# A change to a kernel

A Trainium2 kernel in raw Bass. Each change is traced through the code before it is run; then its result is given, and at the end why.

## The inputs

From the reference program:

~~~python
D_MODEL = 2048
BATCH = 1
SEQ = 256
DEPTH = 2
EXPAND = 2
W_MIX = EXPAND * D_MODEL
W_CONV = W_MIX // 2
CONV_GROUPS = 16
CONV_WIDTH = 3
N_RET_HEADS = 8
W_RET = W_MIX - W_CONV
RET_DV = W_RET // N_RET_HEADS
RET_DK = RET_DV // 2
W_QK = N_RET_HEADS * RET_DK
RET_CHUNK = 128
ROPE_THETA = 10000.0
NORM_EPS = 1e-6
W_IN_SPLITS = (W_CONV, W_CONV, W_CONV, W_CONV, W_QK, W_QK, W_RET, W_RET)
W_IN_TOTAL = sum(W_IN_SPLITS)
kernel_name = "hybrid_shortconv_retention_parallel_heads"
_drawn_inputs = setup_inputs
def setup_inputs(seed: int = 0) -> dict:
    key = jax.random.key(seed)
    ks = jax.random.split(key, 12)
    f32 = jnp.float32
    x = jax.random.normal(ks[0], (BATCH, SEQ, D_MODEL), f32)
    c = jax.random.normal(ks[1], (BATCH, D_MODEL), f32)
    offset = jax.random.randint(ks[2], (BATCH, 1), 0, 1024, dtype=jnp.int32)
    positions = jnp.arange(SEQ, dtype=jnp.int32)[None, :] + offset
    norm_pre = 1.0 + 0.05 * jax.random.normal(ks[3], (DEPTH, D_MODEL), f32)
    norm_post = 1.0 + 0.05 * jax.random.normal(ks[4], (DEPTH, D_MODEL), f32)
    w_ada = 0.1 * D_MODEL ** -0.5 * jax.random.normal(ks[5], (DEPTH, D_MODEL, 3 * D_MODEL), f32)
    b_ada = 0.01 * jax.random.normal(ks[6], (DEPTH, 3 * D_MODEL), f32)
    w_in = D_MODEL ** -0.5 * jax.random.normal(ks[7], (DEPTH, D_MODEL, W_IN_TOTAL), f32)
    conv_w = CONV_WIDTH ** -0.5 * jax.random.normal(ks[8], (DEPTH, CONV_WIDTH, W_CONV), f32)
    gn_gain = 1.0 + 0.05 * jax.random.normal(ks[9], (DEPTH, W_RET), f32)
    w_out = W_MIX ** -0.5 * jax.random.normal(ks[10], (DEPTH, W_MIX, D_MODEL), f32)
    return {"x": x, "c": c, "positions": positions, "norm_pre": norm_pre, "norm_post": norm_post,
            "w_ada": w_ada, "b_ada": b_ada, "w_in": w_in, "conv_w": conv_w,
            "gn_gain": gn_gain, "w_out": w_out}
def setup_inputs(seed=0):
    import zlib
    import numpy as np
    out = dict(_drawn_inputs(seed))
    spreads = {}
    factors = {'norm_pre': 6.423, 'norm_post': 8.0, 'b_ada': 3.971, 'gn_gain': 200.0}
    for name, (base, spread) in spreads.items():
        noise = np.random.default_rng([zlib.crc32(name.encode()), seed]).standard_normal(out[name].shape)
        drawn = base * np.exp(spread * noise) if base else spread * noise
        out[name] = __import__('jax').numpy.asarray(drawn.astype(out[name].dtype))
    for name, factor in factors.items():
        out[name] = (out[name] * factor).astype(out[name].dtype)
    return out
~~~

## The kernel

This version passes the check below. Parts that the changes do not touch are left out, as marked.

~~~python
import math
from collections import namedtuple
from contextlib import ExitStack
from itertools import chain
import numpy as np
import concourse.bass as bass
from concourse import mybir
F32 = mybir.dt.float32
F32R = mybir.dt.float32r
I32 = mybir.dt.int32
ALU = mybir.AluOpType
ACT = mybir.ActivationFunctionType
P = 128
D = 2048
S = 256
LAYERS = 2
KT = D // P
NT = S // P
# ... lines 19 to 24 left out
EPS = 1e-6
# ... lines 26 to 29 left out
BLK = 512
TILES = BLK // P
CK = 4
GROUPS = KT // CK
TURNS = 4
NB = D // BLK
OUT_CH = 2 * D // (CK * P)
# ... lines 37 to 40 left out
BLOCKS = 7
# ... lines 42 to 45 left out
FRONT_GROUPS = ((0, 2), (2, 2), (4, 4), (8, 4), (12, 4))
# ... lines 47 to 49 left out
def chunk_table():
    table, q = [], 0
    for g, (k0, tiles) in enumerate(FRONT_GROUPS):
# ... lines 53 to 55 left out
        if g == EARLY_AFTER:
            for b in EARLY:
                table.append(Chunk(False, 0, 1, b, 0, q, True, True, 0, 2))
                q += 1
    for l in range(LAYERS):
        for j in range(1 if l == 0 else 0, TURNS):
            for b in range(BLOCKS):
                start = 1 if (l, j) == (0, 1) and b in EARLY else 0
                for g in range(start, GROUPS):
                    table.append(Chunk(False, l, j, b, g, q, g == start, g == GROUPS - 1, CK * g, 2))
                q += 1
        for nb in range(NB):
            for w in range(OUT_CH):
                table.append(Chunk(True, l, nb, 0, w, q, w == 0, w == OUT_CH - 1, CK * OUT_ORDER[w], 2))
            q += 1
    return table
CH = chunk_table()
AT_IN = {(c.l, c.j, c.b, c.g): n for n, c in enumerate(CH) if not c.out}
AT_OUT = {(c.l, c.j, c.g): n for n, c in enumerate(CH) if c.out}
FRONT = len(FRONT_GROUPS) * BLOCKS + len(EARLY)
HALVES = [sum(c.halves for c in CH[:n]) for n in range(len(CH) + 1)]
SPILL = 2
PART_NO, FIN_NO = {}, {}
for c in CH[:FRONT]:
# ... lines 80 to 82 left out
        FIN_NO[c.g, c.b] = len(FIN_NO) + 1
NEXT = AT_IN[1, 0, 0, 0]
BY_TILES = [(AT_OUT[l, NB - 1, OUT_CH - 2], AT_OUT[l, NB - 1, OUT_CH - 1]) for l in range(LAYERS)] + [(NEXT, NEXT + 1)]
# ... lines 86 to 98 stand in the diff
FRONT_BLOCKS = 2 * len(FRONT_GROUPS)
FRONT_VECTOR = {k: () for k in range(6)}
FRONT_VECTOR.update({6: (1, 3), 7: (1,), 8: (1, 3), 9: (1,)})
# ... lines 102 to 113 left out
Steps_at = namedtuple("Steps_at", "rope radd trq qkt v scores p inner stats sgr yn mult tr yrhi yrlo"
                      " gcopy cu back tap sg gate ymul trg yhi ylo")
USUAL = Steps_at(rope=5, radd=6, trq=6, qkt=8, v=9, scores=7, p=9, inner=9, stats=11, sgr=13, yn=13, mult=14,
                 tr=14, yrhi=16, yrlo=17, gcopy=17, cu=21, back=22, tap=(22, 24, 25), sg=25, gate=29,
                 ymul=30, trg=30, yhi=32, ylo=33)
FIRST = Steps_at(rope=2, radd=3, trq=4, qkt=6, v=3, scores=6, p=8, inner=9, stats=11, sgr=7, yn=13, mult=13,
# ... lines 120 to 128 left out
ADA = [(part, g) for g in range(GROUPS) for part in (1, 0)]
# ... lines 130 to 141 left out
    return sum(on_vector(*c) == on_vector(k, kc) for c in upto)
def front_last(k):
    return max(kc for m, kc in FRONT_CHUNKS if m == k and not on_vector(k, kc))
# ... lines 145 to 156 stand in the diff
RINGS = {True: [what for what in LOADS if what[0] == "front"], False: [what for what in LOADS if what[0] != "front"]}
PLACE = {what: i for ring in RINGS.values() for i, what in enumerate(ring)}
def stage_values():
    out = {}
    for ring in RINGS.values():
        at = [0] * SLOTS
        for i, (kind, n, kc) in enumerate(ring):
            at[i % SLOTS] += 32 if kind == "w" and not CH[n].out and CH[n].b == QK else 16
# ... lines 165 to 167 left out
def build(nc, x, c, positions, norm_pre, norm_post, w_ada, b_ada, w_in, conv_w, gn_gain, w_out,
          consts, decay, out):
    ctx = ExitStack()
    with ctx:
# ... lines 172 to 181 left out
        def sb(name, shape, dt=F32):
            return place(name, shape, dt)[0]
        def sem(name):
            return ctx.enter_context(nc.semaphore(name))
# ... lines 186 to 188 left out
        xt = sb("xt", [P, NT, D])
        stage = sb("stage", [P, SLOTS, CK, BLK])
        w_hi = sb("w_hi", [P, RING, 2, BLK], F32R)
        w_lo = sb("w_lo", [P, RING, 2, BLK], F32R)
        R1, R2, R3 = (sb(f"R{i}", [P, 4, S]) for i in (1, 2, 3))
        R4, at_r4 = place("R4", [P, 4, S])
        v_sb = sb("v_sb", [P, NT, BLK])
        dec = sb("dec", [P, 2, S])
        cos_t = sb("cos_t", [P, NT, HALF])
        sin_t = sb("sin_t", [P, NT, HALF])
        acc = sb("acc", [P, BLK])
        acc2 = sb("acc2", [P, BLK])
        diag = sb("diag", [P, NT, P])
        ident = sb("ident", [P, P + HALF])
        ones = sb("ones", [P, P])
        prm = sb("prm", [P, PRM])
        mod = sb("mod", [P, LAYERS, 2 * KT])
        ga = sb("ga", [P, LAYERS, KT])
        c_sum = sb("c_sum", [P, CK])
        c_silu = sb("c_silu", [P, KT])
        stats = sb("stats", [P, 4, 6])
        mv = sb("mv", [P, 4, 2])
# ... lines 211 to 217 stand in the diff
        pos_i = sb("pos_i", [P, NT], I32)
        pos_f = sb("pos_f", [P, NT])
        assert top[0] <= nc.sbuf_usable_end, top
        rows, _ = place("rows", [P, 2, D], F32, at_h)
        og, _ = place("og", [P, NT, D], F32, at_h + 4 * 2 * D)
        part, _ = place("part", [P, BLOCKS, NT, BLK], F32, at_yc)
        next_hi, _ = place("next_hi", [P, 2, 2, BLK], F32R, at_yr)
        next_lo, _ = place("next_lo", [P, 2, 2, BLK], F32R, at_yr + 4 * 4 * BLK)
        front_stage, _ = place("front_stage", [P, SLOTS - 1, CK, BLK], F32, at_yr)
        front_last_stage, _ = place("front_last_stage", [P, CK, BLK], F32, at_h + 4 * 2 * S * 3 * CK)
        early = [place(f"early{i}", [P, NT, BLK], F32, at)[0]
                 for i, at in enumerate((at_yr + 4 * 2 * S * 3 * CK, at_yr + 4 * 2 * S * (3 * CK + 2), at_yc + 4 * 2 * S * (3 * CK + 2)))]
        taps = [place(f"taps{j}", [P, CONV_K, BLK], F32, at_yr + 4 * 2 * S * 4 * (j + 1) + (0 if j else 4 * 2 * S * 4))[0]
                for j in range(TURNS - 1)]
        behind = [place(f"behind{j}", [P, 2, NT, BLK], F32, at_yc + 4 * 2 * S * 4 * j)[0] for j in range(TURNS)]
        behind_0, _ = place("behind_0", [P, 2, NT, BLK], F32, at_yr + 4 * 2 * S * 4)
        c_cols, _ = place("c_cols", [P, KT, COL], F32, at_r4)
        def wide(t):
            return t[:, :, :].rearrange("p a s -> p (a s)")
        def tok(t):
            return wide(t).rearrange("p (i n) -> p i n", i=NT)
        def psum(name):
            return ctx.enter_context(nc.psum_tensor(name, [P, NT, BLK], F32))
        Z = [psum("Z0"), psum("Z1")]
        A, B = psum("A"), psum("B")
# ... lines 243 to 253 left out
        s_pe = sem("half_chunks_multiplied")
        s_z = [sem(f"z_free{i}") for i in range(2)]
# ... lines 256 to 268 left out
        s_xsq = sem("x_squared")
        s_var = sem("variance_done")
        s_pow = sem("rstd_done")
# ... lines 272 to 274 left out
        s_tmp = sem("h_full")
        s_hhi = sem("h_hi_done")
        s_h = sem("h_split")
# ... lines 278 to 306 left out
        s_ym = sem("yconv_done")
        s_yhi = sem("yconv_hi_done")
        s_ylo = sem("yconv_split")
# ... lines 310 to 315 stand in the diff
        s_pd = sem("pool_step")
        block = ctx.enter_context(nc.Block())
        class Chain:
            def __init__(self, eng, s):
                self.eng, self.s, self.n = eng, s, 0
            def then(self, ins):
                ins.then_inc(self.s, 1)
                self.n += 1
            def wait(self):
                self.eng.wait_ge(self.s, self.n)
# ... lines 326 to 329 left out
        def z_free(q):
            return s_z[q % 2], (q - FRONT) // 2 + 1
        def block_no(t, b):
            return CH[AT_IN[t // TURNS, t % TURNS, b, GROUPS - 1]].q
        def taken(t, b):
# ... lines 335 to 338 left out
            return z_free(block_no(t, b))
        def fin(b):
            return FIN_NO[LAST_GROUP, b]
        def front_tile(k, kc):
            i = PLACE["front", k, kc] % SLOTS
            cols = P * FRONT_GROUPS[k // 2][1]
# ... lines 345 to 347 left out
        def front_rows_of(k, kc):
            rows = CK * CK // FRONT_GROUPS[k // 2][1]
# ... lines 350 to 368 left out
        def gate_buf(t):
            return part[:, GB, :, :] if t == 0 else tok(R2)
        def sgr_buf(t):
            return part[:, GR, :, :] if t == 0 else tok(R2)
        def yn_buf(t):
            return part[:, QK, :, :] if t == 0 else tok(R1)
        def p_buf(t):
            at = part[:, VV, :, :].rearrange("p a s -> p (a s)") if t < 2 else wide(R4)
# ... lines 377 to 379 left out
        def tap_row(t, k):
            row = taps[t % TURNS][:, k, :] if t % TURNS < TURNS - 1 else v_sb[:, k, :] if k < 2 else acc2[:, :]
            return row.rearrange("p (o f) -> p o f", o=1).broadcast_to([P, NT, BLK])
        def gate_bank(t):
            return four(B if t == 0 else A)
        def w_bufs(n, h):
            if n == NEXT:
# ... lines 387 to 389 left out
        def w_free(n, h):
            if n == NEXT:
                return HALVES[AT_OUT[0, NB - 1, OUT_ORDER.index(GROUPS + 1)] + 1]
# ... lines 393 to 395 left out
            return HALVES[m] + k + 1
        def unit_tiles(half):
            return range(4) if half is None else range(2 * half, 2 * half + 2)
        def tokens(i):
# ... lines 400 to 405 stand in the diff
        def _(sp):
            def rows_of(w, kc):
                return w[kc * CK * P:(kc + 1) * CK * P, :].rearrange("(a p) n -> p a n", p=P)
            for i in range(NT):
                sp.dma_start(xt[:, i, :], x[0, i * P:(i + 1) * P, :]).then_inc(s_x, 16)
            for what in LOADS:
# ... lines 412 to 414 left out
                if i >= SLOTS:
                    was, m, k = ring[i - SLOTS]
                    if was == "w":
                        sp.wait_ge(s_lo, HALVES[m + 1])
                    elif was == "front":
# ... lines 420 to 424 left out
                if kind == "front":
                    k0, tiles = FRONT_GROUPS[n // 2]
                    at, rows_ = front_rows_of(n, kc)
                    col = (1 - n % 2) * D + k0 * P
                    src = w_ada[0, at * P:(at + rows_) * P, col:col + tiles * P].rearrange("(a p) n -> p a n", p=P)
                    sp.dma_start(front_tile(n, kc)[0], src).then_inc(s_fstage[slot], 16)
                elif kind == "ada":
                    part_, g = ADA[n]
                    col = part_ * D + g * BLK
                    sp.dma_start(dst, rows_of(w_ada[1, :, :], kc)[:, :, col:col + BLK]).then_inc(s_stage[slot], 16)
# ... lines 435 to 438 left out
                else:
# ... lines 440 to 443 left out
                    else:
# ... lines 445 to 451 left out
                        else:
                            col = BLOCK_COL[ch.b] + ch.j * BLK
                            sp.dma_start(dst[:, 0:tiles, :], src[:, :, col:col + BLK]).then_inc(s_stage[slot], 16)
# ... lines 455 to 460 left out
            for i in range(NT):
                for piece in range(2):
                    sp.wait_ge(s_xn, 4 + 2 * i + piece + 1)
                    cols = slice(piece * D // 2, (piece + 1) * D // 2)
                    sp.dma_start(out[0, i * P:(i + 1) * P, cols], xt[:, i, cols]).then_inc(s_out, 16)
            sp.wait_ge(s_out, 16 * 2 * NT)
        @block.scalar
        def _(act):
            N = nc.scalar
            def cast(n, h):
                if h == 0:
                    act.wait_ge(s_stage[slot_of(n)], STAGED["w", n, 0])
                if w_free(n, h):
                    act.wait_ge(s_pe, w_free(n, h))
                N.copy(w_bufs(n, h)[0], stage[:, slot_of(n), 2 * h:2 * h + 2, :]).then_inc(s_hi, 1)
            def h_unit(l, g, half, i):
                group = g if l else max(m for m, (k0, _) in enumerate(FRONT_GROUPS) if k0 <= 4 * g + 2 * half)
                act.wait_ge(s_ga, len(FRONT_GROUPS) * l + group + 1)
                act.wait_ge(s_xt, COLUMN[l, group, i] + 1)
                if GROUPS * l + g >= 2:
                    before = GROUPS * l + g - 2
                    act.wait_ge(s_h, group_units(before // GROUPS, before % GROUPS))
                for t in unit_tiles(half):
                    k = 4 * g + t
                    src = xt_bank(l, g)[:, :, t * P:(t + 1) * P]
                    dst = tmp_buf(g)[:, t, :].rearrange("p (i n) -> p i n", i=NT)
                    if i is not None:
                        src, dst = src[:, i, :], dst[:, i, :]
                    ins = N.activation(dst, src, ACT.Identity, bias=mod[:, l, k:k + 1], scale=ga[:, l, k:k + 1])
                ins.then_inc(s_tmp, 1)
                if l == 0:
                    act.wait_ge(s_tmp, UNIT[l, g, half, i] + 1)
                    k = unit_tiles(half)
                    N.copy(H[:, CK * g + k.start:CK * g + k.stop, 0:S], tmp_buf(g)[:, k.start:k.stop, :])\
                        .then_inc(s_hhi, 1)
            def h_full(l, k0, tiles):
                for k in range(k0, k0 + tiles, 2):
                    h_unit(l, k // 4, k % 4 // 2, None)
            def x_scaled(g):
                if g == 0:
                    act.wait_ge(s_pow, 1)
                else:
                    act.wait_ge(s_xt, COLUMN[0, g - 1, None] + 1)
                k0, tiles = FRONT_GROUPS[g]
                for i in range(NT):
                    ins = N.activation(v_sb[:, i, 0:P * tiles], xt[:, i, P * k0:P * (k0 + tiles)], ACT.Copy,
                                       scale=rs2[:, NT + i:NT + i + 1])
                ins.then_inc(s_xs, 1)
            def square(l, nb, i):
                if i == 0:
                    act.wait_ge(s_o0, NB * l + nb + 1)
                else:
                    act.wait_ge(s_pe, HALVES[AT_OUT[l, nb, OUT_CH - 1] + 1])
                if l + nb:
                    act.wait_ge(s_sq, 2 * (NB * l + nb - 1) + i + 1)
                zz = Z[CH[AT_OUT[l, nb, 0]].q % 2]
                N.activation(tok(R3)[:, i, :], zz[:, i, :], ACT.Square,
                             accum_out=ssq[:, i, nb:nb + 1]).then_inc(s_sq, 1)
# ... lines 519 to 530 stand in the diff
                act.dma_start(R1[48 * l:48 * l + 48, 0, 0:P], b_ada[l, :].rearrange("(r q) -> r q", q=P))\
                    .then_inc(s_par, 16)
                act.dma_start(R1[16 * l:16 * l + 16, 1, 0:P], norm_pre[l, :].rearrange("(r q) -> r q", q=P))\
                    .then_inc(s_par, 16)
                act.dma_start(R1[32 + 16 * l:48 + 16 * l, 1, 0:P], gn_gain[l, :].rearrange("(r q) -> r q", q=P))\
                    .then_inc(s_par, 16)
                act.dma_start(R1[48 * l:48 * l + 48, 2, 0:P],
                              conv_w[l, :, :].rearrange("k (r q) -> (k r) q", q=P)).then_inc(s_par, 16)
            for i in range(NT):
                act.dma_start(pos_i[:, i:i + 1], positions[0, i * P:(i + 1) * P].rearrange("(p o) -> p o", o=1))\
                    .then_inc(s_pos, 16)
# ... lines 542 to 548 stand in the diff
            N.activation(c_silu[:, :], prm[:, PRM_C:PRM_C + KT], ACT.Silu).then_inc(s_cs, 1)
            x_scaled(0)
            cast(0, 0)
            h_full(0, *FRONT_GROUPS[0])
            for n, ch in enumerate(CH):
                if n:
                    cast(n, 0)
                if 0 <= n - SPILL < FRONT and CH[n - SPILL].g == 0:
                    was = CH[n - SPILL]
                    act.wait_ge(s_pe, HALVES[n - SPILL + 1])
                    N.copy(early[EARLY.index(was.b)][:, :, :] if was.j else part[:, was.b, :, :], Z[was.q % 2][:, :, :])\
                        .then_inc(s_part, 1)
                if n < FRONT and ch.j == 0 and ch.b == 0 and ch.g < LAST_GROUP:
                    x_scaled(ch.g + 1)
                if n == AT_IN[0, 0, 0, 2]:
                    act.wait_ge(s_ang, 1)
# ... lines 565 to 572 stand in the diff
                    act.wait_ge(s_pe, HALVES[AT_OUT[ch.l, 0, 0]])
                    gate_bias = b_ada[ch.l, 2 * D:3 * D]
                    act.dma_start(rows[:, 0, :], gate_bias.partition_broadcast(P)).then_inc(s_rows, 16)
# ... lines 576 to 593 stand in the diff
                        act.wait_ge(s_trq, t + 1)
                        if t == 0:
                            act.wait_ge(s_h, group_units(0, GROUPS - 1))
                        else:
                            act.wait_ge(*taken(t - 1, GB))
                        N.copy(R3[:, :, :], four(B)).then_inc(s_qkt, 1)
                    if s == at.v and t > 0:
# ... lines 601 to 604 left out
                        N.copy(v_sb[:, :, :], z_of(t, VV)).then_inc(taken(t, VV)[0], 1)
                    if s == at.sgr:
# ... lines 607 to 611 left out
                        N.activation(sgr_buf(t), z_of(t, GR), ACT.Silu).then_inc(taken(t, GR)[0], 1)
                    if s == at.yn:
                        act.wait_ge(s_rs, t + 1)
                        act.wait_ge(s_trq, t + 1)
                        for q in range(4):
                            h, i = divmod(q, 2)
                            ins = N.activation(yn_buf(t)[:, i, h * DV:(h + 1) * DV], B[:, h, i * DV:(i + 1) * DV],
# ... lines 619 to 637 left out
                    if s == at.gcopy and t > 0:
                        act.wait_ge(*z_done(t, GC))
                        act.wait_ge(s_sc, t + 1)
                        N.copy(gc_buf(t), z_of(t, GC)).then_inc(taken(t, GC)[0], 1)
# ... lines 642 to 651 left out
                    if s == at.sg:
# ... lines 653 to 657 left out
                        N.activation(sg_buf(t), z_of(t, GG), ACT.Silu).then_inc(taken(t, GG)[0], 1)
                    if s == at.yhi:
                        act.wait_ge(s_trg, t + 1)
                        N.copy(YC[:, 4 * (t % TURNS):4 * (t % TURNS) + 4, 0:S], gate_bank(t)).then_inc(s_yhi, 1)
            squares(1, NB - 1)
        @block.vector
        def _(dve):
            V = nc.vector
            me = Chain(dve, s_vd)
            def low(n, h):
                hi, lo = w_bufs(n, h)
                dve.wait_ge(s_hi, HALVES[n] + h + 1)
                V.tensor_tensor(lo, stage[:, slot_of(n), 2 * h:2 * h + 2, :], hi.bitcast(F32), ALU.subtract)\
                    .then_inc(s_lo, 1)
            def ada_chunk(what, kc, count):
# ... lines 673 to 681 left out
                for a in range(CK):
# ... lines 683 to 686 left out
                    else:
                        ins = V.scalar_tensor_tensor(acc[:, :], w, c_silu[:, k:k + 1], acc[:, :],
                                                     ALU.mult, ALU.add)
                    if a < CK - 1:
                        me.then(ins)
                        me.wait()
                    else:
                        ins.then_inc(s_adac, 1)
            def mods(k, l, part_, k0, tiles, bank):
                dve.wait_ge(s_sum, k + 1)
                cols = slice(part_ * KT + k0, part_ * KT + k0 + tiles)
                me.then(V.tensor_reduce(c_sum[:, 0:tiles], bank[:, 0:P * tiles].rearrange("p (t r) -> p t r", r=P),
                                        mybir.AxisListType.X, ALU.add))
                me.wait()
                V.tensor_tensor(mod[:, l, cols], c_sum[:, 0:tiles],
                                prm[:, PRM_B + 48 * l + cols.start:PRM_B + 48 * l + cols.stop], ALU.add)\
                    .then_inc(s_mod, 1)
            def gains(l, k0, tiles, count):
                dve.wait_ge(s_mod, count)
                V.scalar_tensor_tensor(ga[:, l, k0:k0 + tiles], mod[:, l, KT + k0:KT + k0 + tiles], 1.0,
                                       prm[:, PRM_PRE + KT * l + k0:PRM_PRE + KT * l + k0 + tiles],
                                       ALU.add, ALU.mult).then_inc(s_ga, 1)
            def h_split(l, g, half, i=None):
                k, lo = unit_tiles(half), tokens(i)
                tmp = tmp_buf(g)[:, k.start:k.stop, lo]
                k, hi = slice(4 * g + k.start, 4 * g + k.stop), slice(S + lo.start, S + lo.stop)
                unit = UNIT[l, g, half, i]
                if l:
                    dve.wait_ge(s_tmp, unit + 1)
                    V.tensor_copy(H[:, k, lo], tmp).then_inc(s_hhi, 1)
                dve.wait_ge(s_hhi, unit + 1)
                V.tensor_tensor(H[:, k, hi], tmp, H[:, k, lo].bitcast(F32), ALU.subtract).then_inc(s_h, 1)
            def variance(src, col):
                var = var2[:, col:col + 1]
                me.then(V.tensor_reduce(var, src, mybir.AxisListType.X, ALU.add))
                me.wait()
                V.tensor_scalar(var, var, 1.0 / D, EPS, ALU.mult, ALU.add).then_inc(s_var, 1)
            def diagonal(i):
                V.tensor_scalar(diag[:, i, :], ident[:, 0:P], rs2[:, NT + i:NT + i + 1], None, ALU.mult)\
                    .then_inc(s_diag, 1)
            def gated(l, nb, i):
# ... lines 728 to 743 stand in the diff
                variance(ssq[:, i, :], i)
                gated(l, NB - 1, i)
# ... lines 746 to 761 stand in the diff
                    dve.wait_ge(s_taps, 16 * CONV_K * (t + 1))
                    dve.wait_ge(s_in, t + 1)
                    if t:
                        dve.wait_ge(s_trg, t)
                    dve.wait_ge(*taken(t, UU))
                    me.then(V.tensor_tensor(tok(R4), cu_buf(t), row, ALU.mult))
# ... lines 768 to 770 left out
                me.then(V.tensor_tensor(at_, at_, row, ALU.mult))
                me.wait()
                ins = V.tensor_tensor(tok(R4), tok(R4), at_, ALU.add)
                if n_back == CONV_K - 1:
                    ins.then_inc(s_cv, 1)
                else:
                    me.then(ins)
            def front_rows(k, kc):
                tile, sem_, value = front_tile(k, kc)
                at, rows_ = front_rows_of(k, kc)
                sums = front_acc(k)[:, 0:P * FRONT_GROUPS[k // 2][1]]
# ... lines 782 to 785 left out
                for a in range(rows_):
                    c_a = c_silu[:, at + a:at + a + 1]
                    if (kc, a) == (first, 0):
                        ins = V.tensor_scalar(sums, tile[:, a, :], c_a, None, ALU.mult)
                    else:
                        me.wait()
                        ins = V.scalar_tensor_tensor(sums, tile[:, a, :], c_a, sums, ALU.mult, ALU.add)
                    me.then(ins)
                me.wait()
                dve.sem_inc(s_fv, 1)
            def front_row(k):
                cols = slice(0, P * FRONT_GROUPS[k // 2][1])
                dve.wait_ge(s_front, front_done(k, front_last(k)))
                if not FRONT_VECTOR[k]:
                    if k > 1:
                        dve.wait_ge(s_sum, k - 1)
                    V.tensor_copy(front_acc(k)[:, cols], A[:, k % 2, cols]).then_inc(s_row, 1)
                else:
                    V.tensor_tensor(front_acc(k)[:, cols], A[:, k % 2, cols], front_acc(k)[:, cols], ALU.add)\
# ... lines 805 to 809 left out
            def front_split(g):
                k0, tiles = FRONT_GROUPS[g]
                for k in range(k0, k0 + tiles, 2):
                    h_split(0, k // 4, k % 4 // 2)
            V.memset(ones[:, :], 1.0).then_inc(s_ones, 1)
            V.memset(c_cols[:, :, :], 0.0).then_inc(s_ones, 1)
            for i, (col, n) in enumerate(((PRM_PRE, 80), (PRM_B, 96), (PRM_CW, 96))):
                dve.wait_ge(s_tp, i + 1)
# ... lines 818 to 824 stand in the diff
            front_mods(1)
            low(0, 0)
# ... lines 827 to 832 stand in the diff
                    was = CH[n - SPILL]
                    dve.wait_ge(s_pe, HALVES[n - SPILL + 1])
                    if was.g == 1:
# ... lines 836 to 838 left out
                    dst = v_sb[:, :, :] if (was.g, was.b) == (LAST_GROUP, VV) else part[:, was.b, :, :]
                    V.tensor_tensor(dst, Z[was.q % 2][:, :, :], part[:, was.b, :, :], ALU.add).then_inc(s_fin, 1)
                for b in EARLY:
                    last = AT_IN[0, 1, b, GROUPS - 1]
                    if n == last + SPILL:
                        dve.wait_ge(s_pe, HALVES[last + 1])
                        dve.wait_ge(s_part, PART_NO[1, b])
# ... lines 846 to 872 stand in the diff
                    front_row(FRONT_ROW[n])
                if n in FRONT_H:
                    front_split(FRONT_H[n])
# ... lines 876 to 878 left out
                if ch.l == 1 and not ch.out and ch.j == 0 and ch.b == QK and ch.g > 1:
                    for half in range(2):
                        h_split(1, ch.g, half)
# ... lines 882 to 891 left out
                if ch.out and ch.g in GATE_CHUNKS:
                    kc = GATE_CHUNKS.index(ch.g)
                    ada_chunk(("gate", NB * ch.l + ch.j, kc), kc, ada_seen)
                    ada_seen += 1
# ... lines 896 to 901 stand in the diff
                    at, s = steps(t), n - base(t)
                    if s == at.rope:
                        every = [tab[:, :, :].rearrange("p i (o f) -> p i o f", o=1).broadcast_to([P, NT, 8, HALF])
                                 for tab in (cos_t, sin_t)]
                        z = z_of(t, QK).rearrange("p i (o f) -> p i o f", f=HALF)
                        r1, r2 = (tok(r).rearrange("p i (o f) -> p i o f", f=HALF) for r in (R1, R2))
                        if t == 0:
                            dve.wait_ge(s_tab, 1)
                            dve.wait_ge(s_fin, fin(QK))
                            dve.wait_ge(s_h, group_units(0, GROUPS - 1))
# ... lines 912 to 914 left out
                        V.tensor_tensor(r1, z, every[0], ALU.mult)
                        V.tensor_tensor(r2, z, every[1], ALU.mult).then_inc(taken(t, QK)[0], 1)
                    if s == at.radd:
                        r1, r2 = (wide(r).rearrange("p (o e f) -> p o e f", e=2, f=HALF) for r in (R1, R2))
                        dve.wait_ge(*taken(t, QK))
                        V.tensor_tensor(r1[:, :, 0, :], r1[:, :, 0, :], r2[:, :, 1, :], ALU.subtract)
                        V.tensor_tensor(r1[:, :, 1, :], r1[:, :, 1, :], r2[:, :, 0, :], ALU.add).then_inc(s_rope, 1)
                    if s == at.p:
# ... lines 923 to 926 left out
                        for h in range(2):
                            V.tensor_tensor(p_buf(t)[:, h, 0:S], A[:, h, 0:S], dec[:, h, :], ALU.mult)
                            ins = V.tensor_tensor(p_buf(t)[:, h, S:S + P], A[:, h, S:S + P], dec[:, h, 0:P], ALU.mult)
                        ins.then_inc(s_p, 1)
                    if s == at.stats:
# ... lines 932 to 934 left out
                        me.wait()
# ... lines 936 to 940 left out
                    if s == at.mult:
                        dve.wait_ge(s_yn, t + 1)
                        dve.wait_ge(*taken(t, GR))
                        V.tensor_tensor(yn_buf(t), yn_buf(t), sgr_buf(t), ALU.mult).then_inc(s_mult, 1)
                    if s == at.yrlo:
                        dve.wait_ge(s_yrhi, t + 1)
                        for e in range(TILES):
                            k = 4 * (t % TURNS) + e
                            gain = prm[:, PRM_GN + KT * (t // TURNS) + k:PRM_GN + KT * (t // TURNS) + k + 1]
                            ins = V.scalar_tensor_tensor(YR[:, k, S:2 * S], four(A)[:, e, :], gain,
                                                         YR[:, k, 0:S].bitcast(F32), ALU.mult, ALU.subtract)
                        ins.then_inc(s_yrlo, 1)
                    if s == at.cu:
# ... lines 954 to 958 left out
                        V.tensor_tensor(cu_buf(t), z_of(t, UU), gc_buf(t), ALU.mult).then_inc(taken(t, UU)[0], 1)
# ... lines 960 to 962 left out
                    if s == at.gate:
# ... lines 964 to 969 left out
                        V.tensor_tensor(gate_buf(t), z_of(t, GB), sg_buf(t), ALU.mult).then_inc(taken(t, GB)[0], 1)
                    if s == at.ymul:
                        dve.wait_ge(*taken(t, GB))
                        dve.wait_ge(s_cv, t + 1)
                        V.tensor_tensor(tok(R4), gate_buf(t), tok(R4), ALU.mult).then_inc(s_ym, 1)
# ... lines 975 to 984 left out
        def _(pool):
            G = nc.gpsimd
            me = Chain(pool, s_pd)
            def step(ins):
                me.then(ins)
                me.wait()
            def rstd(k, cols):
                pool.wait_ge(s_var, k)
                G.tensor_tensor(rs2[:, cols], var2[:, cols], mhalf[:, cols], ALU.pow).then_inc(s_pow, 1)
# ... lines 994 to 1023 left out
            def zeros(t):
# ... lines 1025 to 1028 left out
                me.wait()
# ... lines 1030 to 1032 left out
            for t in range(ALL_TURNS):
# ... lines 1034 to 1039 left out
                me.wait()
                me.then(G.tensor_tensor(rs4[:, :], rs4[:, :], mhalf[:, :], ALU.pow))
                me.then(G.tensor_scalar(nb4[:, :], mv[:, :, 0], -1.0, None, ALU.mult))
                me.wait()
                G.tensor_tensor(nb4[:, :], nb4[:, :], rs4[:, :], ALU.mult).then_inc(s_rs, 1)
# ... lines 1045 to 1051 left out
        def _(pe):
            T = nc.tensor
            I = ident[:, 0:P]
            def z_wait(n):
# ... lines 1056 to 1058 left out
                was = CH[ch.q - 2]
                if ch.q - 2 < FRONT and was.g == 0:
                    pe.wait_ge(s_part, PART_NO[was.j, was.b])
                elif ch.q - 2 < FRONT:
                    pe.wait_ge(s_fin, FIN_NO[was.g, was.b])
                else:
                    pe.wait_ge(*z_free(ch.q - 2))
            def products(n, h, i):
                ch = CH[n]
                z = Z[ch.q % 2]
# ... lines 1069 to 1081 left out
                if i == 0 and ch.out and ch.last and h == 1:
                    ins.then_inc(s_o0, 1)
                if i == NT - 1:
                    ins.then_inc(s_pe, 1)
            def by_tiles(pair):
                z_wait(pair[0])
# ... lines 1088 to 1103 stand in the diff
            def front_chunk(k, kc):
                tile, sem_, value = front_tile(k, kc)
                at, rows_ = front_rows_of(k, kc)
# ... lines 1107 to 1115 left out
            def bridge(dst, times):
                for _ in range(times):
                    T.matmul(dst[:, 0:2 * P], I, prm[:, 0:2 * P], start=True, stop=True)
# ... lines 1119 to 1133 left out
            def x_columns(l, g, tile=None):
                for i in range(NT) if tile is None else (tile,):
                    for k in range(CK * g, CK * g + CK):
                        t = k % 4
                        ins = T.matmul(xt_bank(l, g)[:, i, t * P:(t + 1) * P], xt[:, i, k * P:(k + 1) * P],
                                       diag[:, i, :], start=True, stop=True)
                ins.then_inc(s_xt, 1)
# ... lines 1141 to 1146 left out
            for i, n in enumerate((80, 96, 96)):
                src = (1, 0, 2)[i]
                T.transpose((Z[0], Z[0], Z[1])[i][:, i % 2, 0:n], R1[0:n, src, 0:P], ident[0:n, 0:n]).then_inc(s_tp, 1)
# ... lines 1150 to 1154 left out
                    if k == 0:
                        front_columns(0)
            bridge(Z[0][:, 0, :], 8)
# ... lines 1158 to 1169 stand in the diff
                if n not in chain(*BY_TILES):
                    z_wait(n)
                    for h in range(ch.halves):
                        if not ch.out and ch.b == QK and ch.j == 0:
                            k = ch.k0 + 2 * h
                            pe.wait_ge(s_h, UNIT[ch.l, k // 4, k % 4 // 2, None] + 1)
# ... lines 1176 to 1178 left out
                        pe.wait_ge(s_lo, HALVES[n] + h + 1)
# ... lines 1180 to 1184 left out
                if n < FRONT and ch.j == 0 and ch.g < LAST_GROUP:
                    if ch.b == 1:
                        pe.wait_ge(s_tmp, FRONT_GROUPS[ch.g + 1][0] // 2)
# ... lines 1188 to 1190 left out
                if n == NEXT + 1:
                    pe.wait_ge(s_tmp, group_units(1, 1))
                    x_columns(1, 3)
# ... lines 1194 to 1205 left out
                if ch.out and ch.g == GATE_SUM:
# ... lines 1207 to 1211 left out
                    T.matmul(B[:, 0, :], ones[:, :], acc[:, :], start=True, stop=True).then_inc(s_gsum, 1)
                for t in turn_of(n):
                    at, s = steps(t), n - base(t)
                    if s == at.trq:
                        pe.wait_ge(s_rope, t + 1)
                        if t == 0:
                            pe.wait_ge(s_tmp, group_units(0, GROUPS - 1))
# ... lines 1219 to 1222 left out
                        if t == TURNS:
                            pe.wait_ge(s_tmp, group_units(1, GROUPS - 1))
                        turned(four(B), tok(R1)).then_inc(s_trq, 1)
# ... lines 1226 to 1255 left out
                    if s == at.trg:
# ... lines 1257 to 1259 left out
                        turned(gate_bank(t), tok(R4)).then_inc(s_trg, 1)
# ... lines 1261 to 1271 left out
def kernel(**inputs):
# ... lines 1273 to 1276 left out
    for name in _INS:
        a = np.ascontiguousarray(inputs[name])
        arrays[f"in_{name}"] = a
        args.append(nc.dram_tensor(f"in_{name}", a.shape, mybir.dt.from_np(a.dtype), kind="ExternalInput").ap())
    for name, a in zip(("consts", "decay"), constants()):
        arrays[name] = a
        args.append(nc.dram_tensor(name, a.shape, F32, kind="ExternalInput").ap())
    args.append(nc.dram_tensor("out", (1, S, D), F32, kind="ExternalOutput").ap())
# ... lines 1285 to 1287 left out
~~~

## The check

Each version is built for the chip and then run in the instruction-level simulator with its race detector on. The run must end, and the outputs must be finite and agree with the reference within bounds. A version can fail by a data race, a semaphore race, a deadlock, NaN or inf, wrong values, a read of memory that it has not written, or a refusal by the build. The simulator fills memory that was never written with NaN and refuses most reads of bytes that still belong to an earlier tile.

## Change 1, to the kernel above

~~~diff
--- before.py
+++ after.py
@@ -86,13 +86,12 @@
 IN_RING = [(n, h) for n, c in enumerate(CH) if n != NEXT for h in range(c.halves)]
 RING_NO = {nh: u for u, nh in enumerate(IN_RING)}
 UNITS = [(0, g, half, None) for g in range(GROUPS) for half in range(2)]
-UNITS += [(1, g, None, i) for i in range(NT) for g in range(2)]
+UNITS += [(1, g, half, i) for i in range(NT) for g in range(2) for half in range(2)]
 UNITS += [(1, g, half, None) for g in range(2, GROUPS) for half in range(2)]
 UNIT = {u: k for k, u in enumerate(UNITS)}
 COLUMNS = [(0, g, None) for g in range(len(FRONT_GROUPS))]
-COLUMNS += [(1, g, i) for i in range(NT) for g in range(3)] + [(1, 3, None)]
+COLUMNS += [(1, g, i) for i in range(NT) for g in range(2)] + [(1, g, None) for g in (2, 3)]
 COLUMN = {u: k for k, u in enumerate(COLUMNS)}
-COLUMN[1, 2, None] = COLUMN[1, 2, NT - 1]
 FRONT_CHUNKS = [(2 * g + part, kc) for g, (_, tiles) in enumerate(FRONT_GROUPS) for part in range(2)
                 for kc in range(tiles)]
 FRONT_FIRST = 2 * FRONT_GROUPS[0][1]
@@ -145,12 +144,12 @@
 def load_table():
     table = [("front", k, kc) for k, kc in FRONT_CHUNKS[:FRONT_FIRST]]
     for n, c in enumerate(CH):
+        table.append(("w", n, 0))
         for m, at in enumerate(ADA_CHUNKS):
             if n in at:
                 table.append(("ada", m, at.index(n)))
         if c.out and c.g in GATE_CHUNKS:
             table.append(("gate", NB * c.l + c.j, GATE_CHUNKS.index(c.g)))
-        table.append(("w", n, 0))
         table += [("front", k, kc) for k, kc in front_loaded(n)]
     return table
 LOADS = load_table()
@@ -211,7 +210,11 @@
         rs4 = sb("rs4", [P, 4])
         nb4 = sb("nb4", [P, 4])
         ssq = sb("ssq", [P, NT, NB])
-        xsq = sb("xsq", [P, NT, 2])
+        xsq = sb("xsq", [P, NT])
+        x_floor = sb("x_floor", [P, NT])
+        ogsq = sb("ogsq", [P, NT, NB])
+        xog = sb("xog", [P, NT, NB])
+        terms = sb("terms", [P, NT, 2])
         var2 = sb("var2", [P, 2 * NT])
         rs2 = sb("rs2", [P, 2 * NT])
         mhalf = sb("mhalf", [P, 4])
@@ -310,6 +313,8 @@
         s_o0 = sem("out_first_tile")
         s_sq = sem("o_squared")
         s_og = sem("o_gated")
+        s_ogsq = sem("gated_o_squared")
+        s_cross = sem("x_times_gated_o_summed")
         s_xn = sem("x_new")
         s_out = sem("out_stored")
         s_vd = sem("vector_step")
@@ -400,6 +405,10 @@
             return slice(0, S) if i is None else slice(i * P, (i + 1) * P)
         def group_units(l, g):
             return max(k for k, u in enumerate(UNITS) if u[0:2] == (l, g)) + 1
+        def og_no(l, nb, i):
+            if l == 0:
+                return NT * nb + i + 1
+            return NT * NB + nb + 1
         def tmp_buf(g):
             return (R1, R3)[g % 2]
         @block.sync
@@ -519,12 +528,12 @@
             def squares(l, nb):
                 for i in range(NT):
                     square(l, nb, i)
-            def x_squares(i):
-                for piece in range(2):
-                    act.wait_ge(s_xn, 2 * i + piece + 1)
-                    junk = wide((R2, R4)[piece]) if i == 0 else part[:, piece, :, :].rearrange("p a s -> p (a s)")
-                    N.activation(junk, xt[:, i, piece * D // 2:(piece + 1) * D // 2], ACT.Square,
-                                 accum_out=xsq[:, i, piece:piece + 1]).then_inc(s_xsq, 1)
+            def og_square(nb, i):
+                act.wait_ge(s_og, og_no(0, nb, i))
+                if nb + i:
+                    act.wait_ge(s_ogsq, NT * nb + i)
+                N.activation(wide(R4)[:, 0:BLK], og[:, i, nb * BLK:(nb + 1) * BLK], ACT.Square,
+                             accum_out=ogsq[:, i, nb:nb + 1]).then_inc(s_ogsq, 1)
             act.dma_start(ident[:, :], consts).then_inc(s_par, 16)
             act.dma_start(R1[64:80, 1, 0:P], c[0, :].rearrange("(r q) -> r q", q=P)).then_inc(s_par, 16)
             for l in range(LAYERS):
@@ -542,7 +551,7 @@
             act.wait_ge(s_x, 32)
             for i in range(NT):
                 N.activation(part[:, 2 * i:2 * i + 2, :, :].rearrange("p a b c -> p (a b c)"), xt[:, i, :], ACT.Square,
-                             accum_out=xsq[:, i, 0:1]).then_inc(s_xsq, 1)
+                             accum_out=xsq[:, i:i + 1]).then_inc(s_xsq, 1)
             act.wait_ge(s_prm, 2)
             act.wait_ge(s_ones, 2)
             N.activation(c_cols[:, :, 0], prm[:, PRM_C:PRM_C + KT], ACT.Silu).then_inc(s_cs, 1)
@@ -565,8 +574,10 @@
                     N.activation(sin_t[:, :, :], wide(R2)[:, 0:NT * HALF], ACT.Sin).then_inc(s_sin, 1)
                     N.activation(cos_t[:, :, :], wide(R2)[:, 0:NT * HALF], ACT.Sin, scale=0.5).then_inc(s_sin, 1)
                 if n == NEXT + 1:
-                    x_squares(0)
                     square(0, NB - 1, 1)
+                    h_unit(1, 0, 0, 0)
+                    og_square(NB - 1, 1)
+                    h_unit(1, 0, 1, 0)
                 if ch.halves > 1:
                     cast(n, 1)
                 if ch.out and ch.j == 0 and ch.g == 2:
@@ -576,18 +587,22 @@
                     act.dma_start(rows[:, 1, :], norm_post[ch.l, :].partition_broadcast(P)).then_inc(s_rows, 16)
                 if n == NEXT:
                     square(0, NB - 1, 0)
+                    og_square(NB - 1, 0)
                 if n == NEXT + 1:
+                    for half in range(2):
+                        h_unit(1, 1, half, 0)
                     for g in range(2):
-                        h_unit(1, g, None, 0)
-                    x_squares(1)
-                    for g in range(2):
-                        h_unit(1, g, None, 1)
+                        for half in range(2):
+                            h_unit(1, g, half, 1)
                 if n in FRONT_H:
                     h_full(0, *FRONT_GROUPS[FRONT_H[n]])
                 if ch.l == 1 and not ch.out and ch.j == 0 and ch.b == QK and ch.g > 1:
                     h_full(1, CK * ch.g, CK)
                 if ch.out and ch.g == 1 and ch.j > 0:
                     squares(ch.l, ch.j - 1)
+                if ch.out and ch.g == 3 and ch.j > 0 and ch.l == 0:
+                    for i in range(NT):
+                        og_square(ch.j - 1, i)
                 for t in turn_of(n):
                     at, s = steps(t), n - base(t)
                     if s == at.qkt:
@@ -728,16 +743,45 @@
                 zz = Z[CH[AT_OUT[l, nb, 0]].q % 2]
                 if i == 0:
                     dve.wait_ge(s_gp, NB * l + nb + 1)
-                dve.wait_ge(s_sq, 2 * (NB * l + nb) + i + 1)
-                V.tensor_tensor(og[:, i, nb * BLK:(nb + 1) * BLK], zz[:, i, :], wide(R1)[:, 0:BLK], ALU.mult)\
-                    .then_inc(s_og if i == 0 else z_free(CH[AT_OUT[l, nb, 0]].q)[0], 1)
+                if l == 0 and nb == NB - 1:
+                    dve.wait_ge(*((s_o0, NB) if i == 0 else (s_pe, HALVES[AT_OUT[0, nb, OUT_CH - 1] + 1])))
+                else:
+                    dve.wait_ge(s_sq, 2 * (NB * l + nb) + i + 1)
+                V.tensor_tensor(og[:, i, nb * BLK:(nb + 1) * BLK], zz[:, i, :], wide(R2)[:, 0:BLK], ALU.mult)\
+                    .then_inc(s_og if l == 0 or i == 0 else z_free(CH[AT_OUT[l, nb, 0]].q)[0], 1)
+            def cross(nb, i):
+                cols = slice(nb * BLK, (nb + 1) * BLK)
+                dve.wait_ge(s_og, og_no(0, nb, i))
+                if i:
+                    dve.wait_ge(s_cross, nb + 1)
+                elif nb:
+                    dve.wait_ge(*z_free(CH[AT_OUT[0, nb - 1, 0]].q))
+                V.tensor_tensor_reduce(wide(R4)[:, BLK:2 * BLK], og[:, i, cols], xt[:, i, cols], 2.0, 0.0,
+                                       ALU.mult, ALU.add, xog[:, i, nb:nb + 1])\
+                    .then_inc(*((s_cross, 1) if i == 0 else (z_free(CH[AT_OUT[0, nb, 0]].q)[0], 1)))
+            def x_variance(i):
+                sums = [terms[:, i, k:k + 1] for k in range(2)]
+                if i == 0:
+                    dve.wait_ge(s_cross, NB)
+                else:
+                    dve.wait_ge(*z_free(CH[AT_OUT[0, NB - 1, 0]].q))
+                me.then(V.tensor_reduce(sums[0], xog[:, i, :], mybir.AxisListType.X, ALU.add))
+                dve.wait_ge(s_ogsq, NT * (NB - 1) + i + 1)
+                me.then(V.tensor_reduce(sums[1], ogsq[:, i, :], mybir.AxisListType.X, ALU.add))
+                dve.wait_ge(s_pow, 2 + 2 * i)
+                me.wait()
+                me.then(V.tensor_scalar(sums[1], sums[1], rs2[:, i:i + 1], sums[0], ALU.mult, ALU.add))
+                me.wait()
+                me.then(V.tensor_scalar(sums[1], sums[1], rs2[:, i:i + 1], x_floor[:, i:i + 1], ALU.mult, ALU.add))
+                me.wait()
+                V.tensor_scalar(var2[:, NT + i:NT + i + 1], sums[1], D * EPS, 1.0 / D, ALU.max, ALU.mult).then_inc(s_var, 1)
             def gate_row(l, nb):
                 dve.wait_ge(s_rows, 32 * (l + 1))
                 dve.wait_ge(s_gsum, NB * l + nb + 1)
                 cols = slice(nb * BLK, (nb + 1) * BLK)
-                me.then(V.tensor_tensor(wide(R1)[:, 0:BLK], B[:, 0, :], rows[:, 0, cols], ALU.add))
+                me.then(V.tensor_tensor(wide(R2)[:, 0:BLK], B[:, 0, :], rows[:, 0, cols], ALU.add))
                 me.wait()
-                V.tensor_tensor(wide(R1)[:, 0:BLK], wide(R1)[:, 0:BLK], rows[:, 1, cols], ALU.mult)\
+                V.tensor_tensor(wide(R2)[:, 0:BLK], wide(R2)[:, 0:BLK], rows[:, 1, cols], ALU.mult)\
                     .then_inc(s_gp, 1)
             def o_end(l, i):
                 dve.wait_ge(s_sq, 2 * (NB * l + NB - 1) + i + 1)
@@ -746,16 +790,13 @@
             def x_new(l, i, piece):
                 if piece == 0:
                     dve.wait_ge(s_pow, 2 + 2 * i if l == 0 else 6 + i)
-                    if i == 0:
-                        dve.wait_ge(s_og, NB * (l + 1))
+                    if i == 0 or l == 0:
+                        dve.wait_ge(s_og, og_no(l, NB - 1, i))
                     else:
                         dve.wait_ge(*z_free(CH[AT_OUT[l, NB - 1, 0]].q))
                 cols = slice(piece * D // 2, (piece + 1) * D // 2)
                 V.scalar_tensor_tensor(xt[:, i, cols], og[:, i, cols], rs2[:, i:i + 1], xt[:, i, cols],
                                        ALU.mult, ALU.add).then_inc(s_xn, 1)
-            def x_end(i):
-                dve.wait_ge(s_xsq, 2 + 2 * i + 2)
-                variance(xsq[:, i, :], NT + i)
             def conv_tap(t, n_back):
                 row, b = tap_row(t, CONV_K - 1 - n_back), behind_buf(t)
                 if n_back == 0:
@@ -818,7 +859,8 @@
                 V.tensor_copy(prm[:, col:col + n], (Z[0], Z[0], Z[1])[i][:, i % 2, 0:n]).then_inc(s_prm, 1)
             dve.wait_ge(s_prm, 3)
             dve.wait_ge(s_xsq, 2)
-            V.tensor_scalar(var2[:, NT:2 * NT], xsq[:, :, 0], 1.0 / D, EPS, ALU.mult, ALU.add).then_inc(s_var, 1)
+            V.tensor_scalar(var2[:, NT:2 * NT], xsq[:, :], 1.0 / D, EPS, ALU.mult, ALU.add).then_inc(s_var, 1)
+            me.then(V.tensor_scalar(x_floor[:, :], xsq[:, :], D * EPS, None, ALU.add))
             front_row(0)
             front_mods(0)
             front_row(1)
@@ -827,6 +869,9 @@
             h_split(0, 0, 0)
             ada_seen = 0
             for n, ch in enumerate(CH):
+                if n == NEXT + 1:
+                    dve.wait_ge(s_pow, 3)
+                    diagonal(0)
                 if n:
                     low(n, 0)
                 if 0 <= n - SPILL < FRONT and CH[n - SPILL].g > 0:
@@ -846,27 +891,33 @@
                         V.tensor_tensor(z_of(1, b), Z[block_no(1, b) % 2][:, :, :], z_of(1, b), ALU.add)\
                             .then_inc(z_free(block_no(1, b))[0], 1)
                 if n == NEXT + 1:
-                    x_end(0)
+                    gated(0, NB - 1, 1)
                     dve.wait_ge(s_sq, 2 * NB)
                     variance(ssq[:, 1, :], 1)
-                    gated(0, NB - 1, 1)
-                    dve.wait_ge(s_pow, 3)
-                    diagonal(0)
+                    cross(NB - 1, 1)
+                    h_split(1, 0, 0, 0)
+                    x_variance(1)
+                    x_new(0, 1, 0)
+                    h_split(1, 0, 1, 0)
+                    dve.wait_ge(s_pow, 5)
+                    diagonal(1)
                 if ch.halves > 1:
                     low(n, 1)
                 if n == NEXT:
-                    o_end(0, 0)
-                    for piece in range(2):
-                        x_new(0, 0, piece)
+                    gated(0, NB - 1, 0)
+                    dve.wait_ge(s_sq, 2 * NB - 1)
+                    variance(ssq[:, 0, :], 0)
+                    cross(NB - 1, 0)
+                    x_variance(0)
+                    x_new(0, 0, 0)
                 if n == NEXT + 1:
+                    for half in range(2):
+                        h_split(1, 1, half, 0)
+                    x_new(0, 0, 1)
+                    x_new(0, 1, 1)
                     for g in range(2):
-                        x_new(0, 1, g)
-                        h_split(1, g, None, 0)
-                    x_end(1)
-                    dve.wait_ge(s_pow, 5)
-                    diagonal(1)
-                    for g in range(2):
-                        h_split(1, g, None, 1)
+                        for half in range(2):
+                            h_split(1, g, half, 1)
                 if n in FRONT_MOD:
                     front_mods(FRONT_MOD[n])
                 if n in FRONT_ROW:
@@ -896,6 +947,8 @@
                 if ch.out and ch.g == 1 and ch.j > 0:
                     for i in range(NT):
                         gated(ch.l, ch.j - 1, i)
+                        if ch.l == 0:
+                            cross(ch.j - 1, i)
                 if ch.out and ch.g == GATE_AT:
                     gate_row(ch.l, ch.j)
                 for t in turn_of(n):
@@ -1088,16 +1141,16 @@
                 for i in range(NT):
                     for n in pair:
                         if n == NEXT + 1 and i == 0:
-                            bridge(B[:, 1, :], 4)
                             pe.wait_ge(s_diag, 2)
                             for g in range(2):
                                 x_columns(1, g, 1)
                         if n == NEXT + 1 and i == 1:
                             pe.wait_ge(s_tmp, group_units(1, 0))
-                            x_columns(1, 2, 1)
+                            pe.wait_ge(s_xn, 2 * NT)
+                            x_columns(1, 2)
                         for h in range(2):
                             if n >= NEXT and not CH[n].out:
-                                pe.wait_ge(s_h, UNIT[1, n - NEXT, None, i] + 1)
+                                pe.wait_ge(s_h, UNIT[1, n - NEXT, h, i] + 1)
                             if i == 0:
                                 pe.wait_ge(s_lo, HALVES[n] + h + 1)
                             products(n, h, i)
@@ -1158,12 +1211,9 @@
             for n, ch in enumerate(CH):
                 if n == NEXT:
                     z_wait(n)
-                    bridge(Z[ch.q % 2][:, 0, :], 4)
                     pe.wait_ge(s_diag, 1)
                     for g in range(2):
                         x_columns(1, g, 0)
-                    pe.wait_ge(s_tmp, UNIT[1, 0, None, 0] + 1)
-                    x_columns(1, 2, 0)
                 for pair in BY_TILES:
                     if n == pair[1]:
                         by_tiles(pair)
~~~

### Trace

1. Hunks in diff order.
 - UNITS/COLUMNS: layer-1 groups 0 and 1 are split by half and tile; (1,2) becomes one column unit.
 - load_table: "w" moves before ada and gate in the `stage` ring.
 - Buffers: `xsq` is reshaped; `x_floor`, `ogsq`, `xog`, `terms` are added.
 - Semaphores: `s_ogsq`, `s_cross` and `og_no` are added.
 - Scalar: `x_squares` gives way to `og_square` (junk in R4[0:512]); `h_unit` calls are split and reordered.
 - Vector: the gate row moves from R1 to R2; `gated` releases differently; `cross`, `x_variance` and `x_floor` are added; `x_end` is removed; the NEXT and NEXT+1 order changes.
 - PE: two bridges are removed; waits use halves; `x_columns(1, 2)` is done whole.

2. Unit numbers. Layer 0 takes 0..7. Layer 1 gives (g0h0,t0)=8, (g0h1,t0)=9, (g1h0,t0)=10, 11, then tile 1 as 12..15, and groups 2 and 3 as 16..19. `group_units(1,0)`=14 and `group_units(1,1)`=16. Scalar issues (1,0,0,0), (1,0,1,0), (1,1,*,0), (1,0,*,1), (1,1,*,1), and Vector splits in the same order, so `s_tmp`, `s_hhi` and `s_h` count correctly.

3. Columns: five front, then (1,0,0)=5, (1,1,0)=6, (1,0,1)=7, (1,1,1)=8, (1,2)=9, (1,3)=10. PE issues exactly that order. `h_full(1, 8, 4)` asks for COLUMN[1,2,None], which now exists.

4. Load order. Vector at chunk n does `low(n, 0)`, `low(n, 1)`, then ada or gate. The ring now holds w, then ada or gate, which matches consumption. Slots come from PLACE, and the reuse wait reads the ring's own earlier entry. The ada side of that wait is left out.

5. Is the algebra right? x_new = x + r·og, so its sum of squares is (r·Σog² + 2Σx·og)·r + Σx². `cross` scales by 2.0, the two `tensor_scalar` steps do the nesting, and `x_floor` adds D·EPS. Multiplying by 1/D gives mean + EPS. `xt` still holds the old x: `cross(3,0)` precedes `x_new(0,0,0)`, and `cross(3,1)` precedes `x_new(0,1,0)`. Both pointer scalars are F32. `me.wait()` stands before each dependent step.

6. `s_og`: layer 0 adds two per nb. `og_no(0,0,0)`=1, `og_no(0,2,1)`=6, `og_no(0,3,1)`=8. Layer 1 adds one per nb, giving 9..12, and `x_new(1,0,0)` waits for 12. `s_ogsq`: nb 0..2 give 6 at chunks g==3, NEXT gives 7 and NEXT+1 gives 8; `x_variance` waits for 7 and 8. `s_cross` reaches 4 with `cross(3,0)`.

7. Z release. `gated(0,nb,1)` no longer releases; `cross(nb,1)` does, once per block, after its `s_og` wait. For nb=3 `gated` no longer waits for Scalar's `square`, so could PE overwrite Z before the square has read it? `dve.wait_ge(s_sq, 2 * NB)` stands before `cross(NB - 1, 1)`, so the release carries the square.

8. Without that `s_sq` wait, `gated(0,3,0)` and `square(0,3,0)` both start on `s_o0` ≥ 4 and both read Z[:,0,:], one bank. The same holds for tile 1 on `s_pe`. The Trainium skill (PSUM) says that ScalarE and VectorE reads of one bank and quadrant at the same time raise a collision on hardware. Both accesses are reads, so no byte depends on their order. Whether the simulator's detector counts two reads is not visible. This stays open as the main risk.

9. Deadlock walk. Vector at NEXT: `gated(3,0)` needs `s_gp` 4 and `s_o0` 4, from `by_tiles` of the last out pair. Scalar's square gives `s_sq` 7, and og_square gives 7 after `s_og` 7. Vector's variance makes `s_var` 2 and Pool `s_pow` 2; `x_variance(0)` makes `s_var` 3. At NEXT+1 `diagonal(0)` waits for `s_pow` 3, which frees PE's `s_diag` 1 and columns (1,0,0), (1,1,0). Scalar's `h_unit(1,0,0,0)` needs `s_xt` 6 and precedes `og_square(3,1)`. That needs `s_og` 8, from a `gated` that Vector issues before any wait on `h_unit`. `x_variance(1)` gets `s_ogsq` 8, and `s_pow` 4 follows `s_var` 4. `diagonal(1)` follows `s_pow` 5. PE's `s_diag` 2 comes after only `s_h` 10, which Vector reaches before that diagonal. Variances still arrive as o0, x0, o1, x1, in Pool's old count order. No cycle appears.

10. PE reads of `xt`. Columns g 0 and 1 read k 0..7, which is piece 0. `s_diag` 1 is incremented by a Vector instruction behind `x_new(0,0,0)`, and `s_diag` 2 by one behind `x_new(0,1,0)`. The Vector queue is strict FIFO; a completion increment on a later Vector instruction also stands for an earlier one in `radd`, where only the second `tensor_tensor` increments `s_rope`. `x_columns(1, 2)` needs piece 1 of both tiles: `s_xn` ≥ 4 counts all four. Its bank was paired with group 0 by the old waits, and `s_tmp` ≥ 14 covers every group-0 read.

11. R1/R2. `h_unit(1,0,0,0)` now writes R1 while `gated(0,3,1)` may still run; the gate row is in R2, so nothing is lost. Turn 3's `ymul` reads R2 on Vector near the start of the out phase. GATE_AT is left out, but the row needs four gate chunks and the PE sum first, and both accesses are on Vector. Turn 4's rope writes R2 on Vector behind `gated`.

12. R4. `og_square` uses columns 0..511 and `cross` 512..1023, so they are disjoint. PE's turn-3 `trg` read is finished: Scalar waited on `s_trg` before `yhi`. Turn 4 writes R4 on Vector after the wait for `s_ogsq` 8. R3 is written by square and later `h_unit(1,1)`, both on Scalar; no wait between them is traced here.

13. H aliases. `rows` covers H tiles 0..7 and `og` covers 8..15. The early `h_split` calls touch tiles 0..7 after the last `gate_row`. Groups 2 and 3 come after every `x_new` and after `s_ogsq` 8.

14. `by_tiles` waits `UNIT[1, n - NEXT, h, i]`; half h covers tiles 2h and 2h+1, the two that `h_split` wrote. The removed bridges carried no wait. New tensors total about 90 bytes before padding; the SBUF sum cannot be formed.

15. Weighing: counts, releases and algebra all close. The riskiest access is the unordered pair of Z reads in step 8. Overwriting is closed by `dve.wait_ge(s_sq, 2 * NB)`; a detector that counts paired reads would report it. The forecast is a pass, with that bank conflict as the alternative.

Verdict before the run: it passes the check (chance of passing: 70 in 100).

### Result

The version failed with a data race.

~~~text
PsumBankConflict: PSUM bank conflict (core 0): Activation READ(Z0) and the earlier DVE READ(Z0) both use PSUM bank 0, partitions 0-31, and nothing orders them: the earlier instruction is DVE instruction #754 and engine Activation is only synchronized with DVE instructions through #749.
Prior Instruction I-4544 : DVE TensorTensor wait:S[out_first_tile]>=4 out=[dt.float32@og_90_set+1536:[[4096, 128], [1, 512]]] in=[dt.float32@Z0_set:[[1024, 128], [1, 512]], dt.float32@R2_57_set:[[1024, 128], [1, 512]]] op=AluOpType.mult  update:S[o_gated]++1
Current Instruction I-1973 : ACT Activation wait:S[o_squared]>=5 out=[dt.float32@R3_58_set:[[1024, 128], [1, 512]], dt.float32@ssq_78_set+3:[[8, 128], [1, 1]]] in=[dt.float32@Z0_set:[[1024, 128], [1, 512]], 0, 1, 0] func=ActivationFunctionType.Square  update:S[o_squared]++1
~~~

## Trying a fix

Step 8 found it: DVE #754 is `gated(0, 3, 0)` after `out_first_tile` 4; the Activation is `square(0, 3, 0)`, both reading Z0. The new last-block branch in `gated` is the fault; restoring its `s_sq` wait orders both tiles before the existing variance waits.

~~~diff
--- before.py
+++ after.py
@@ -744,8 +744,5 @@
                 if i == 0:
                     dve.wait_ge(s_gp, NB * l + nb + 1)
-                if l == 0 and nb == NB - 1:
-                    dve.wait_ge(*((s_o0, NB) if i == 0 else (s_pe, HALVES[AT_OUT[0, nb, OUT_CH - 1] + 1])))
-                else:
-                    dve.wait_ge(s_sq, 2 * (NB * l + nb) + i + 1)
+                dve.wait_ge(s_sq, 2 * (NB * l + nb) + i + 1)
                 V.tensor_tensor(og[:, i, nb * BLK:(nb + 1) * BLK], zz[:, i, :], wide(R2)[:, 0:BLK], ALU.mult)\
                     .then_inc(s_og if l == 0 or i == 0 else z_free(CH[AT_OUT[l, nb, 0]].q)[0], 1)
~~~

`gated` now waits for `s_sq` 7 and 8 in the last block, so each Z bank is read by Scalar and then by Vector. Scalar issues each square before the `og_square` and before any unit that needs Vector, so no cycle forms. No count or buffer changes. The remaining risk is a later hidden race in the reordered `NEXT + 1` work or turn 4, whose lines are partly left out. Chance of passing: 77 in 100.

The patched version passed the check.

The run confirms that the restored wait removes the reported conflict and that no second fault shows in the check; the patched version was not run on a chip. It cures the fault with needed order. It gives up the last block's freedom to multiply before the square has finished. The later `s_sq` waits at `NEXT` and `NEXT + 1` now repeat `gated`'s own. Another place to order the two reads of Z0 was `square`, with a wait on `s_og` for the last block of layer 0 alone; in any other block `gated` itself waits for the square's `s_sq`, so the two would wait for each other. That form was not run.

## Why change 1 failed

The deciding rule is in the Trainium skill (PSUM): two engines must not access one bank and quadrant at once, and a read against a read counts. Before the change, `gated` waited for the square's own `s_sq` increment, and the `s_sq` waits of the variance work also stood ahead of the last block's `gated` calls. On a chip, reads that overlap mostly return wrong data, and the run ends with status 1004.

The trace in hindsight. Step 8 found the exact pair and cited the right rule, then weakened it: "Both accesses are reads, so no byte depends on their order." That does not follow. The same skill page says that colliding reads mostly get wrong data, with a ScalarE read against a VectorE read measured. What the step left open was "Whether the simulator's detector counts two reads". The check's list of failures does not name bank conflicts; the result shows that such a pair fails the version as a data race.

The printed code had settled the rest: the wait in `gated` was removed for just this block, and `square` gained no wait on `s_og`. Step 15 named the bank conflict as the alternative, yet forecast a pass with the pair still unordered.

Step 7 is right that `dve.wait_ge(s_sq, 2 * NB)` protects Z from being overwritten. That wait comes after `gated(0, NB - 1, 1)`, so it does not order the two reads. The unit, column and semaphore counts in steps 2, 3 and 6 hold.

To carry over. When a change makes a Vector read of PSUM wait on the matmul instead of on the Scalar instruction that reads the same bank, look for another wait that orders the two engines; two reads of one bank and quadrant count as a conflict.
